# Split weight halves moved into one hand-partitioned SBUF tile; small constants allocated earlier; two attention tail tiles share a tag

A Trainium2 kernel in Tile, reviewed for correctness before it was run.

## The reference

~~~python
import jax, jax.numpy as jnp
from jax import lax
import numpy as np
D_MODEL = 2048
BATCH = 1
SEQ = 512
DEPTH = 1
MEM_LEN = 256
HEAD_DIM = 128
MOBA_HEADS = 8
MOBA_BLOCK = 256
MOBA_TOPK = 3
MOBA_Q_CHUNK = 16
DIL_CONFIGS = ((128, 1), (512, 4), (2048, 16))
DIL_HEADS_PER_GROUP = 4
MEM_HEADS = 4
MEM_HEAD_DIM = 256
ROPE_THETA = 10000.0
RMS_EPS = 1e-6
NEG = -1e30
N_BRANCH = 3
W_A = MOBA_HEADS * HEAD_DIM
W_B_QKV = len(DIL_CONFIGS) * DIL_HEADS_PER_GROUP * HEAD_DIM
W_B_OUT = DIL_HEADS_PER_GROUP * HEAD_DIM
W_M = MEM_HEADS * MEM_HEAD_DIM
IN_SPLITS = (W_A, W_A, W_A, W_A, W_B_QKV, W_B_QKV, W_B_QKV, W_B_OUT, W_M, W_M, N_BRANCH * D_MODEL)
IN_WIDTH = sum(IN_SPLITS)
kernel_name = "hybrid_moba_dilated_memory_gated"
def rms_norm(x, g):
    xf = x.astype(jnp.float32)
    y = xf * lax.rsqrt(jnp.mean(xf * xf, axis=-1, keepdims=True) + RMS_EPS)
    return (y * g.astype(jnp.float32)).astype(x.dtype)
def rope(x):
    S, D = x.shape[1], x.shape[-1]
    half = D // 2
    inv = ROPE_THETA ** (-jnp.arange(half, dtype=jnp.float32) / half)
    ang = jnp.arange(S, dtype=jnp.float32)[:, None] * inv[None, :]
    cos = jnp.cos(ang)[None, :, None, :]
    sin = jnp.sin(ang)[None, :, None, :]
    xf = x.astype(jnp.float32)
    x1, x2 = xf[..., :half], xf[..., half:]
    return jnp.concatenate([x1 * cos - x2 * sin, x2 * cos + x1 * sin], axis=-1).astype(x.dtype)
def moba_attention(q, k, v):
    B, S, H, D = q.shape
    C = MOBA_Q_CHUNK
    nb = -(-S // MOBA_BLOCK)
    s_pad = nb * MOBA_BLOCK
    scale = D ** -0.5
    qh = q.transpose(0, 2, 1, 3)
    pad = ((0, 0), (0, 0), (0, s_pad - S), (0, 0))
    kb = jnp.pad(k.transpose(0, 2, 1, 3), pad).reshape(B, H, nb, MOBA_BLOCK, D)
    vb = jnp.pad(v.transpose(0, 2, 1, 3), pad).reshape(B, H, nb, MOBA_BLOCK, D)
    k_mean = jnp.mean(kb.astype(jnp.float32), axis=3)
    gate = jnp.einsum('bhsd,bhnd->bhsn', qh.astype(jnp.float32), k_mean)
    q_blk = jnp.arange(S) // MOBA_BLOCK
    past = jnp.arange(nb)[None, :] < q_blk[:, None]
    gate = jnp.where(past[None, None], gate, -jnp.inf)
    n_sel = max(1, min(MOBA_TOPK, nb - 1))
    _, sel = lax.top_k(gate, n_sel)
    sel_valid = jnp.arange(n_sel)[None, :] < q_blk[:, None]
    nq = S // C
    qc = qh.reshape(B, H, nq, C, D).transpose(2, 0, 1, 3, 4)
    selc = sel.reshape(B, H, nq, C, n_sel).transpose(2, 0, 1, 3, 4)
    validc = sel_valid.reshape(nq, C, n_sel)
    bi = jnp.arange(B)[:, None, None, None]
    hi = jnp.arange(H)[None, :, None, None]
    def chunk(args):
        c, q_c, sel_c, valid_c = args
        start = c * C
        own = start // MOBA_BLOCK
        k_own = lax.dynamic_index_in_dim(kb, own, axis=2, keepdims=False)
        v_own = lax.dynamic_index_in_dim(vb, own, axis=2, keepdims=False)
        k_sel = kb[bi, hi, sel_c]
        v_sel = vb[bi, hi, sel_c]
        s_sel = jnp.einsum('bhqd,bhqnkd->bhqnk', q_c, k_sel,
                           preferred_element_type=jnp.float32) * scale
        s_sel = jnp.where(valid_c[None, None, :, :, None], s_sel, NEG)
        s_own = jnp.einsum('bhqd,bhkd->bhqk', q_c, k_own,
                           preferred_element_type=jnp.float32) * scale
        q_pos = start + jnp.arange(C)
        k_pos = own * MOBA_BLOCK + jnp.arange(MOBA_BLOCK)
        s_own = jnp.where(k_pos[None, :] <= q_pos[:, None], s_own, NEG)
        s_all = jnp.concatenate([s_sel.reshape(B, H, C, n_sel * MOBA_BLOCK), s_own], axis=-1)
        p = jax.nn.softmax(s_all, axis=-1)
        p_sel = p[..., :n_sel * MOBA_BLOCK].reshape(B, H, C, n_sel, MOBA_BLOCK).astype(v.dtype)
        p_own = p[..., n_sel * MOBA_BLOCK:].astype(v.dtype)
        return (jnp.einsum('bhqnk,bhqnkd->bhqd', p_sel, v_sel)
                + jnp.einsum('bhqk,bhkd->bhqd', p_own, v_own))
    out = lax.map(chunk, (jnp.arange(nq), qc, selc, validc))
    return out.transpose(1, 0, 3, 2, 4).reshape(B, S, H, D)
def dilated_group(q, k, v, window, dilation):
    B, S, H, D = q.shape
    band = window // dilation
    L = S // dilation
    nblk = -(-L // band)
    Lp = nblk * band
    scale = D ** -0.5
    def to_sub(t):
        t = t.reshape(B, L, dilation, H, D).transpose(0, 2, 3, 1, 4)
        t = jnp.pad(t, ((0, 0), (0, 0), (0, 0), (0, Lp - L), (0, 0)))
        return t.reshape(B, dilation, H, nblk, band, D)
    def with_prev(t):
        prev = jnp.concatenate([jnp.zeros_like(t[:, :, :, :1]), t[:, :, :, :-1]], axis=3)
        return jnp.concatenate([prev, t], axis=4)
    qs, ks, vs = to_sub(q), with_prev(to_sub(k)), with_prev(to_sub(v))
    s = jnp.einsum('brhnqd,brhnkd->brhnqk', qs, ks, preferred_element_type=jnp.float32) * scale
    n_i = jnp.arange(nblk)[:, None, None]
    q_i = jnp.arange(band)[None, :, None]
    k_i = jnp.arange(2 * band)[None, None, :] - band
    delta = q_i - k_i
    mask = (delta >= 0) & (delta <= band) & ((n_i > 0) | (k_i >= 0))
    s = jnp.where(mask, s, NEG)
    m = jnp.max(s, axis=-1, keepdims=True)
    p = jnp.exp(s - m)
    l = jnp.sum(p, axis=-1, keepdims=True)
    o = jnp.einsum('brhnqk,brhnkd->brhnqd', p, vs.astype(jnp.float32)) / l
    lse = (m + jnp.log(l))[..., 0]
    o = o.reshape(B, dilation, H, Lp, D)[:, :, :, :L].transpose(0, 3, 1, 2, 4).reshape(B, S, H, D)
    lse = lse.reshape(B, dilation, H, Lp)[:, :, :, :L].transpose(0, 3, 1, 2).reshape(B, S, H)
    return o, lse
def dilated_mixture(q, k, v):
    B, S, _, D = q.shape
    G = len(DIL_CONFIGS)
    qg = q.reshape(B, S, G, DIL_HEADS_PER_GROUP, D)
    kg = k.reshape(B, S, G, DIL_HEADS_PER_GROUP, D)
    vg = v.reshape(B, S, G, DIL_HEADS_PER_GROUP, D)
    outs, lses = [], []
    for g, (window, dilation) in enumerate(DIL_CONFIGS):
        o, lse = dilated_group(qg[:, :, g], kg[:, :, g], vg[:, :, g], window, dilation)
        outs.append(o)
        lses.append(lse)
    w = jax.nn.softmax(jnp.stack(lses, axis=0), axis=0)
    out = jnp.sum(w[..., None] * jnp.stack(outs, axis=0), axis=0)
    return out.astype(v.dtype)
def memory_attention(q, mk, mv):
    scale = q.shape[-1] ** -0.5
    s = jnp.einsum('bshd,bmhd->bhsm', q, mk, preferred_element_type=jnp.float32) * scale
    p = jax.nn.softmax(s, axis=-1).astype(mv.dtype)
    return jnp.einsum('bhsm,bmhd->bshd', p, mv)
def setup_inputs(seed: int = 0) -> dict:
    key = jax.random.key(seed)
    ks = jax.random.split(key, 11)
    f32 = jnp.float32
    x = jax.random.normal(ks[0], (BATCH, SEQ, D_MODEL), f32)
    mem = jax.random.normal(ks[1], (BATCH, MEM_LEN, D_MODEL), f32)
    norm_in_g = 1.0 + 0.05 * jax.random.normal(ks[2], (DEPTH, D_MODEL), f32)
    norm_mem_g = 1.0 + 0.05 * jax.random.normal(ks[3], (D_MODEL,), f32)
    w_in = jax.random.normal(ks[4], (DEPTH, D_MODEL, IN_WIDTH), f32) * D_MODEL ** -0.5
    w_mem_kv = jax.random.normal(ks[5], (DEPTH, D_MODEL, 2 * W_M), f32) * D_MODEL ** -0.5
    w_proj_a = jax.random.normal(ks[6], (DEPTH, W_A, D_MODEL), f32) * W_A ** -0.5
    w_proj_b = jax.random.normal(ks[7], (DEPTH, W_B_OUT, D_MODEL), f32) * W_B_OUT ** -0.5
    w_proj_m = jax.random.normal(ks[8], (DEPTH, W_M, D_MODEL), f32) * W_M ** -0.5
    w_out = jax.random.normal(ks[9], (DEPTH, D_MODEL, D_MODEL), f32) * D_MODEL ** -0.5
    norm_final_g = 1.0 + 0.05 * jax.random.normal(ks[10], (D_MODEL,), f32)
    return {"x": x, "mem": mem, "norm_in_g": norm_in_g, "norm_mem_g": norm_mem_g,
            "w_in": w_in, "w_mem_kv": w_mem_kv, "w_proj_a": w_proj_a, "w_proj_b": w_proj_b,
            "w_proj_m": w_proj_m, "w_out": w_out, "norm_final_g": norm_final_g}
def reference(x, mem, norm_in_g, norm_mem_g, w_in, w_mem_kv, w_proj_a, w_proj_b, w_proj_m,
              w_out, norm_final_g):
    B, S, _ = x.shape
    M = mem.shape[1]
    split_points = [int(p) for p in np.cumsum(IN_SPLITS)[:-1]]
    mem_n = rms_norm(mem, norm_mem_g)
    for layer in range(DEPTH):
        h = rms_norm(x, norm_in_g[layer])
        proj = jnp.einsum('bsd,de->bse', h, w_in[layer])
        (qa, ka, va, za, qb, kb, vb, zb, qm, zm, gates) = jnp.split(proj, split_points, axis=-1)
        qa = rope(qa.reshape(B, S, MOBA_HEADS, HEAD_DIM))
        ka = rope(ka.reshape(B, S, MOBA_HEADS, HEAD_DIM))
        va = va.reshape(B, S, MOBA_HEADS, HEAD_DIM)
        ya = moba_attention(qa, ka, va).reshape(B, S, W_A) * jax.nn.silu(za)
        hb = len(DIL_CONFIGS) * DIL_HEADS_PER_GROUP
        qb = rope(qb.reshape(B, S, hb, HEAD_DIM))
        kb = rope(kb.reshape(B, S, hb, HEAD_DIM))
        vb = vb.reshape(B, S, hb, HEAD_DIM)
        yb = dilated_mixture(qb, kb, vb).reshape(B, S, W_B_OUT) * jax.nn.silu(zb)
        mkv = jnp.einsum('bmd,de->bme', mem_n, w_mem_kv[layer])
        mk, mv = jnp.split(mkv, 2, axis=-1)
        ym = memory_attention(qm.reshape(B, S, MEM_HEADS, MEM_HEAD_DIM),
                              mk.reshape(B, M, MEM_HEADS, MEM_HEAD_DIM),
                              mv.reshape(B, M, MEM_HEADS, MEM_HEAD_DIM)).reshape(B, S, W_M)
        ym = ym * jax.nn.silu(zm)
        g_a, g_b, g_m = jnp.split(jax.nn.sigmoid(gates), N_BRANCH, axis=-1)
        merged = (g_a * jnp.einsum('bse,ed->bsd', ya, w_proj_a[layer])
                  + g_b * jnp.einsum('bse,ed->bsd', yb, w_proj_b[layer])
                  + g_m * jnp.einsum('bse,ed->bsd', ym, w_proj_m[layer]))
        x = x + jnp.einsum('bsd,de->bse', merged, w_out[layer])
    return rms_norm(x, norm_final_g)
_drawn_inputs = setup_inputs
def setup_inputs(seed=0):
    import zlib
    import numpy as np
    out = dict(_drawn_inputs(seed))
    spreads = {}
    factors = {'norm_in_g': 7.58, 'norm_mem_g': 8.0}
    for name, (base, spread) in spreads.items():
        noise = np.random.default_rng([zlib.crc32(name.encode()), seed]).standard_normal(out[name].shape)
        drawn = base * np.exp(spread * noise) if base else spread * noise
        out[name] = __import__('jax').numpy.asarray(drawn.astype(out[name].dtype))
    for name, factor in factors.items():
        out[name] = (out[name] * factor).astype(out[name].dtype)
    return out
~~~

## The kernel before

This version passed the check below.

Parts that the change does not touch are left out, as marked.

~~~python
import math
from contextlib import ExitStack
import numpy as np
import concourse.bass as bass
import concourse.tile as tile
from concourse import mybir
from concourse._compat import with_exitstack
F32 = mybir.dt.float32
F32R = mybir.dt.float32r
AF = mybir.ActivationFunctionType
OP = mybir.AluOpType
AX = mybir.AxisListType
P = 128
S = 512
D = 2048
NK = D // P
MEM = 256
HA = 8
HJ = 4
NEG = -1e30
EPS = 1e-6
SCALE = 128 ** -0.5
SCALE_M = 256 ** -0.5
U_QA, U_KA, U_VA, U_ZA = 0, 8, 16, 24
U_QB, U_KB, U_VB, U_ZB = 32, 44, 56, 68
U_QM, U_ZM, U_G = 72, 80, 88
SLOTS = 25
RAWS = 18
FIRST = 3
EARLY = 6
WBUFS = 3
SCRATCH = 4096
APART = 4
@with_exitstack
def trunk_layer(ctx: ExitStack, tc: tile.TileContext, x, xT, mem, memT, gains, gfin, w_in, w_mem, w_pa, w_pb,
                w_pm, w_out, rope, out):
    nc = tc.nc
    sb = ctx.enter_context(tc.tile_pool(name="sb", bufs=1))
    psum = ctx.enter_context(tc.tile_pool(name="psum", bufs=1, space=bass.MemoryType.PSUM))
    dram = ctx.enter_context(tc.tile_pool(name="dram", bufs=1, space=bass.MemoryType.DRAM))
    def acc_bank():
        return psum.tile([P, 512], F32, name="acc", tag="acc", bufs=4)
    def att_bank():
        return psum.tile([P, 512], F32, name="att", tag="att", bufs=4)
    def slot(name, dt=F32):
        return sb.tile([P, 512], dt, name=name, tag="slot", bufs=SLOTS)
    def wide_tile(name, dt=F32):
        return sb.tile([P, 1024], dt, name=name, tag="raw", bufs=RAWS)
    def small(shape, name):
        return sb.tile(shape, F32, name=name, bufs=2 if len(shape) > 3 else 4)
    ident = sb.tile([P, P + 8], F32, name="ident")[:, :P]
    nc.gpsimd.memset(ident, 0.0)
    nc.gpsimd.affine_select(out=ident, in_=ident, pattern=[[-1, P]], base=0, channel_multiplier=1,
                            compare_op=OP.not_equal, fill=1.0)
    def classes():
        cls = slot("cls")[:, :P]
        nc.gpsimd.iota(cls.rearrange("p (m c) -> p m c", c=4), pattern=[[0, 32], [1, 4]], base=0,
                       channel_multiplier=0, allow_small_or_imprecise_dtypes=True)
        return cls
    clsT = att_bank()
    nc.tensor.transpose(clsT[:, :P], classes(), ident)
    rowc = sb.tile([P, 1], F32, name="rowc")
    nc.vector.tensor_copy(rowc, clsT[:, 0:1])
    gains_sb = sb.tile([P, 2, NK], F32, name="gains_sb")
    nc.scalar.dma_start(gains_sb, gains)
    def weight_tiles(n, at):
        return tuple(sb.tile([P, 1040], F32R, name=name, bufs=WBUFS)[:, at:at + n] for name in ("whi", "wlo"))
    def load_half(src, at):
        raw = sb.tile([P, 1024], F32, name="raw", bufs=RAWS)
        nc.sync.dma_start(raw, src)
        hi, lo = weight_tiles(1024, at)
        nc.scalar.activation(hi, raw, AF.Copy)
        nc.vector.tensor_tensor(lo, raw, hi.bitcast(F32), op=OP.subtract)
        return hi, lo
    def load_unit(src, at=0):
        halves = {}
        def cut(c, n):
            h, c = divmod(c, 1024)
            if h not in halves:
                halves[h] = load_half(src[:, h * 1024:(h + 1) * 1024], at)
            return tuple(w[:, c:c + n] for w in halves[h])
        return cut
    def product(ps, cut, base, act, n):
        hi, lo = act
        for i in range(n):
            whi, wlo = cut(base + i * P, P)
            nc.tensor.matmul(ps, whi, hi[i], start=i == 0, stop=False)
            nc.tensor.matmul(ps, whi, lo[i], start=False, stop=False)
            nc.tensor.matmul(ps, wlo, hi[i], start=False, stop=i == n - 1)
    def primed(src, at=0):
        cut = load_unit(src, at)
        cut(0, P)
        return cut
    def project(cut, follower, act, tokens=S, at=0):
        ps = acc_bank()[:, :tokens]
        cut(1024, P)
        product(ps, cut, 0, act, NK)
        return ps, primed(follower, at)
    def product_rows(cut, units, act, tiles):
        hi, lo = act
        banks = [acc_bank() for _ in tiles]
        for u in range(4):
            now = cut
            now(1024, P)
            cut = primed(units[u]) if units[u] is not None else None
            for b, sl in zip(banks, tiles):
                for k in range(4 * u, 4 * u + 4):
                    whi, wlo = now(k % 4 * 512, 512)
                    nc.tensor.matmul(b, hi[k][:, sl], whi, start=k == 0, stop=False)
                    nc.tensor.matmul(b, hi[k][:, sl], wlo, start=False, stop=False)
                    nc.tensor.matmul(b, lo[k][:, sl], whi, start=False, stop=k == NK - 1)
        return banks, cut
    def copied(bank, name, scale=1.0):
        t = slot(name)
        nc.scalar.activation(t, bank, AF.Copy, scale=scale)
        return t
    def times(bank, row, name):
        t = slot(name)
        nc.vector.tensor_tensor(t, bank, row, op=OP.mult)
        return t
    def split_scaled(bank, name, scale):
        hi, lo = slot(name + "h", F32R), slot(name + "l", F32R)
        nc.scalar.activation(hi, bank, AF.Copy, scale=scale)
        nc.vector.scalar_tensor_tensor(lo, bank, scale, hi.bitcast(F32), op0=OP.mult, op1=OP.subtract)
        return hi, lo
    def triple(ps, a, b, start=True, stop=True):
        nc.tensor.matmul(ps, a[0], b[0], start=start, stop=False)
        nc.tensor.matmul(ps, a[0], b[1], start=False, stop=False)
        nc.tensor.matmul(ps, a[1], b[0], start=False, stop=stop)
    def cut(parts, *at):
        return tuple(p[at] for p in parts)
    def split(t, parts=None):
        hi, lo = parts or (slot("shi", F32R), slot("slo", F32R))
        nc.scalar.activation(hi, t, AF.Copy)
        nc.vector.tensor_tensor(lo, t, hi.bitcast(F32), op=OP.subtract)
        return hi, lo
    ones = sb.tile([P, P], F32, name="ones")
    nc.gpsimd.memset(ones, 1.0)
    eps = sb.tile([P, 4], F32, name="eps")
    nc.gpsimd.memset(eps, EPS)
    def rstd(ss, more):
        shape = [P, ss.shape[1]]
        ms, inv, r = small(shape, "ms"), small(shape, "inv"), small(shape, "r")
        nc.vector.scalar_tensor_tensor(ms, ss, 1.0 / D, more, op0=OP.mult, op1=OP.add)
        nc.vector.reciprocal(inv, ms)
        nc.scalar.activation(r, inv, AF.Sqrt)
        if shape[1] == 1:
            nc.vector.scalar_tensor_tensor(inv, r, ms, r, op0=OP.mult, op1=OP.mult)
        else:
            nc.vector.tensor_tensor(inv, r, r, op=OP.mult)
            nc.vector.tensor_tensor(inv, inv, ms, op=OP.mult)
        nc.vector.tensor_scalar(inv, inv, -0.5, 1.5, op0=OP.mult, op1=OP.add)
        nc.vector.tensor_tensor(r, r, inv, op=OP.mult)
        return r
    class Rows:
        def __init__(self, rows, cols, w, gain, parts):
            self.rows, self.cols, self.w, self.gain, self.parts = rows, cols, w, gain, parts
            self.squared, self.sums = 0, sb.tile([P, 4, 4], F32, name=f"sums{w}")[:, :2, :w // P]
            self.raw, self.hi, self.lo = [], [], []
        def load(self):
            n = len(self.raw)
            if self.w < S:
                t = slot("traw")
            else:
                if n % 2 == 0:
                    self.two = wide_tile("xraw")
                t = self.two[:, n % 2 * 512:(n % 2 + 1) * 512]
            self.raw.append(t)
            nc.sync.dma_start(t, self.cols[:, n * 512:(n + 1) * 512])
        def cut(self):
            w, per = self.w, 512 // self.w
            k0 = len(self.hi)
            raw = self.raw[k0 // per]
            hi, lo = self.parts(k0 // per)
            for i in range(per):
                g = self.gain[:, k0 + i:k0 + i + 1]
                sl = slice(i * w, (i + 1) * w)
                nc.scalar.activation(hi[:, sl], raw[:, sl], AF.Copy, scale=g)
                nc.vector.scalar_tensor_tensor(lo[:, sl], raw[:, sl], g, hi[:, sl].bitcast(F32), op0=OP.mult,
                                               op1=OP.subtract)
                self.hi.append(hi[:, sl])
                self.lo.append(lo[:, sl])
        def square(self):
            n = self.squared
            self.squared += 1
            t = wide_tile("rows")
            nc.sync.dma_start(t, self.rows[n // 2 * P:(n // 2 + 1) * P, n % 2 * 1024:(n % 2 + 1) * 1024])
            def use():
                nc.scalar.activation(t, t, AF.Square, accum_out=self.sums[:, n % 2, n // 2:n // 2 + 1])
            return use
        def scales(self, name):
            n = self.w // P
            col = sb.tile([P, n], F32, name=name + "col")
            row = slot(name + "row")[:, :self.w]
            ss = small([P, n], "ss")
            nc.vector.tensor_tensor(ss, self.sums[:, 0], self.sums[:, 1], op=OP.add)
            nc.vector.tensor_copy(col, rstd(ss, eps[:, :n]))
            bank = att_bank()[:, :self.w]
            for t in range(n):
                diag = sb.tile([P, P], F32, name="diag", bufs=1)
                nc.vector.tensor_scalar(diag, ident, col[:, t:t + 1], None, op0=OP.mult)
                nc.tensor.matmul(bank[:, t * P:(t + 1) * P], ones, diag, start=True, stop=True)
            nc.vector.tensor_copy(row, bank)
            return col, row
    whole = [slice(t * P, (t + 1) * P) for t in range(S // P)]
    strided = [slice(r, S, 4) for r in range(4)]
    def silu_rows(ps):
        y = times(ps, hrow, "y")
        nc.scalar.activation(y, y, AF.Silu)
        return y
    held = [sb.tile([P, 2, 512], F32R, name=f"kept{i}") for i in range(NK)]
    kept = [(t[:, 0, :], t[:, 1, :]) for t in held]
    xrows = Rows(x, xT, S, gains_sb[:, 0, :], lambda k: kept[k])
    hT = xrows.hi, xrows.lo
    first = [acc_bank() for _ in range(FIRST)]
    def load_piece(src):
        raw = sb.tile([P, 512], F32, name="raw", tag="raw", bufs=RAWS)
        nc.sync.dma_start(raw, src)
        return raw
    def cut_piece(raw):
        hi, lo = weight_tiles(512, 0)
        nc.scalar.activation(hi, raw, AF.Copy)
        nc.vector.tensor_tensor(lo, raw, hi.bitcast(F32), op=OP.subtract)
        return hi, lo
    squares = []
    for c in range(4):
        for i, ps in enumerate(first):
            if 3 * c + i >= 3:
                squares.append(xrows.square() if len(squares) < 8 else None)
            if 3 * c + i >= 4:
                (squares[3 * c + i - 4] or (lambda: None))()
            if c == 3 and i == FIRST - 1:
                hcol, hrow = xrows.scales("h")
            raw = load_piece(w_in[U_ZM + i][:, c * 512:(c + 1) * 512])
            if i == 0:
                for kk in range(4):
                    xrows.load()
            whi, wlo = cut_piece(raw)
            for kk in range(4):
                if i == 0:
                    xrows.cut()
                k = 4 * c + kk
                sl = slice(kk * P, (kk + 1) * P)
                nc.tensor.matmul(ps, whi[:, sl], hT[0][k], start=k == 0, stop=False)
                nc.tensor.matmul(ps, whi[:, sl], hT[1][k], start=False, stop=False)
                nc.tensor.matmul(ps, wlo[:, sl], hT[0][k], start=False, stop=k == NK - 1)
    zdram = dram.tile([8, P, 512], F32, name="zdram")
    def normalize(k):
        h = xrows.raw[k]
        nc.vector.scalar_tensor_tensor(h, h, gains_sb[:, 0, k:k + 1], hrow, op0=OP.mult, op1=OP.mult)
    mrows = Rows(mem, memT, MEM, gains_sb[:, 1, :], lambda k: (slot("thi", F32R), slot("tlo", F32R)))
    for c in range(4):
        mrows.load()
    wcut = primed(w_in[U_ZM + FIRST])
    for i in range(EARLY):
        if i >= FIRST:
            ps, wcut = project(wcut, w_in[U_ZM + i + 1] if i < EARLY - 1 else w_mem[0], hT,
                               at=0 if i < EARLY - 1 else APART)
            first.append(ps)
            uses = [mrows.square() for _ in range(2 if i < EARLY - 1 else 0)]
# ... lines 261 to 264 left out
            for use in uses:
                use()
            for k in range(*((0, 5), (5, 11), (11, NK))[i - FIRST]):
                normalize(k)
        nc.gpsimd.dma_start(zdram[i], silu_rows(first[i]))
    mT = mrows.hi, mrows.lo
    T = {f: [] for f in ("T1", "T2", "T3")}
    def forms(k):
        g0, g1 = xrows.raw[k], xrows.raw[8 + k]
        b11, b12, b21, b22 = g0[:, :256], g0[:, 256:], g1[:, :256], g1[:, 256:]
        u, v = slot("u"), sb.tile([P, 256], F32, name="halft", tag="halft", bufs=4)
# ... lines 276 to 293 left out
    mkd = dram.tile([4, P, 512], F32, name="mkd")
    mvd = dram.tile([4, P, 512], F32, name="mvd")
    for m in range(8):
        if m % 2 == 0:
            t = slot("mk")
        ps, wcut = project(wcut, w_mem[m + 1], mT, MEM, APART if m < 7 else 0)
        if m == 0:
            mcol, mrow = mrows.scales("m")
        else:
            forms(m - 1)
        nc.vector.tensor_tensor(t[:, m % 2 * MEM:(m % 2 + 1) * MEM], ps, mrow, op=OP.mult)
        if m % 2:
            nc.gpsimd.dma_start(mkd[m // 2], t)
# ... lines 307 to 311 left out
    def half_tile(name):
        return sb.tile([P, 256], F32, name=name, tag="halft", bufs=4)
# ... lines 314 to 330 left out
    class Pair:
# ... lines 332 to 335 left out
        def begin(self):
            if not self.begun:
                self.begun = True
                next(self.todo)
# ... lines 340 to 347 left out
        def steps(self):
            u1, u2 = self.units
            a11, a21, s = quarter(u1, 0), quarter(u2, 0), quarter(u2, 1)
            p1 = parts_1024(a11, APART)
            nc.vector.tensor_tensor(s, a21, s, op=OP.add)
            yield 0
            a12 = quarter(u1, 1)
            p5 = parts_1024(s, APART)
            x = acc_bank()[:, :256]
            seven(x, p1, "B11", start=True)
# ... lines 358 to 360 left out
            yield 1
            p6 = parts_1024(s, APART)
            y = acc_bank()[:, :256]
            seven(y, p5, "T1", start=True)
            nc.vector.tensor_tensor(a21, a21, a11, op=OP.add)
            d = half_tile("hd")
            nc.scalar.copy(d, y)
            yield 2
            p2 = parts_1024(a12, APART)
            seven(x, p6, "T2")
            nc.vector.tensor_tensor(s, s, a12, op=OP.add)
            b = half_tile("hb")
            nc.scalar.copy(b, x)
            yield 3
            q7 = parts_1024(a21, APART)
            z = acc_bank()[:, :256]
            seven(z, p2, "B21", start=True, stop=True)
            g1 = self.g1 = slot("g1")
            nc.vector.tensor_tensor(g1[:, :256], z, a, op=OP.add)
            yield 4
            q3 = parts_1024(s, APART)
            a22 = quarter(u2, 1)
            seven(x, q7, "T3")
            g2 = self.g2 = slot("g2")
            nc.vector.scalar_tensor_tensor(g2[:, 256:], x, -1.0, d, op0=OP.mult, op1=OP.subtract)
            if self.f2 != AF.Copy:
                nc.scalar.activation(g2[:, 256:], g2[:, 256:], self.f2)
            yield 5
            p4 = parts_1024(a22, APART)
            seven(y, q3, "B22", stop=True)
            nc.vector.tensor_tensor(g1[:, 256:], y, b, op=OP.add)
            if self.f1 != AF.Copy:
                nc.scalar.activation(g1, g1, self.f1)
            yield 6
            if self.follower:
                self.follower.begin()
            seven(x, p4, "T4", stop=True)
            nc.scalar.activation(g2[:, :256], x, self.f2, scale=-1.0)
            yield 7
    def queue(pairs):
        for one, two in zip(pairs, pairs[1:]):
            one.follower = two
        return pairs
    def fetched(src, name):
        t = slot(name)
        nc.gpsimd.dma_start(t, src)
        return t
    cos, sin = slot("cos"), slot("sin")
    for i, t in enumerate((cos, sin)):
        nc.sync.dma_start(t, rope[:, i, :])
    def rotate(g, done, by_residue=False):
        t1, t2 = slot("t1"), slot("t2")
        def first():
            nc.vector.tensor_tensor(t1, g, cos, op=OP.mult)
            nc.vector.tensor_tensor(t2[0:64], g[64:128], sin[64:128], op=OP.mult)
        def second():
            nc.vector.tensor_tensor(t2[64:128], g[0:64], sin[0:64], op=OP.mult)
            r = t1
            if by_residue:
                r = slot("qk")
                nc.vector.tensor_tensor(r.rearrange("p (r i) -> p i r", r=4),
                                        t1.rearrange("p (i r) -> p i r", r=4),
                                        t2.rearrange("p (i r) -> p i r", r=4), op=OP.add)
            else:
                nc.vector.tensor_tensor(t1, t1, t2, op=OP.add)
            done(r)
        later.extend((first, second))
    def queries(h):
        return Pair(U_QM + 2 * h, U_QM + 2 * h + 1)
    def query_parts(pr):
        return [split(g) for g in (pr.g1, pr.g2)]
    def turned(pr):
        qk = []
        for g in (pr.g1, pr.g2):
            rotate(g, lambda r: qk.append(split(r)))
        return qk
    def turn_values(pr, h, last):
        bank = att_bank()
        for i in range(4):
            nc.tensor.transpose(bank[:, i * P:(i + 1) * P], pr.g1[:, i * P:(i + 1) * P], ident)
        hi, lo = slot("vh", F32R), slot("vl", F32R)
        nc.scalar.activation(hi[:, :384], bank[:, :384], AF.Copy)
        nc.vector.tensor_tensor(lo[:, :384], bank[:, :384], hi[:, :384].bitcast(F32), op=OP.subtract)
        nc.scalar.copy(last, bank[:, 384:])
        return [cut((hi, lo), every, slice(i * P, (i + 1) * P)) for i in range(3)] + [last]
    def third(h):
        return sb.tile([P, P], F32, name="v3", bufs=2)
    ydram = dram.tile([16, P, 512], F32, name="ydram")
    def kept_y(y, at, stay):
        if stay:
            return lambda: y
        nc.gpsimd.dma_start(ydram[at], y)
        return lambda: fetched(ydram[at], "yf")
    pairs_m = [queries(h) for h in range(4)] + [Pair(U_ZM + 6, U_ZM + 7, AF.Silu, AF.Silu)]
    pairs_a = [(Pair(U_QA + h, U_KA + h), Pair(U_VA + h, U_ZA + h, f2=AF.Silu)) for h in range(HA)]
    pairs_b = [[Pair(U_QB + 4 * g + j, U_KB + 4 * g + j) for g in range(3)]
               + [Pair(U_VB + j, U_VB + 4 + j), Pair(U_VB + 8 + j, U_ZB + j, f2=AF.Silu)] for j in range(HJ)]
    gates = [[Pair(u + i, u + 8 + i, AF.Sigmoid, AF.Sigmoid) for u in (U_G + 32, U_G, U_G + 16)]
             for i in range(8)]
    queue(pairs_m + list(pairs_a[0]))
    queue([p for two in pairs_a[1:] for p in two] + pairs_b[0][:2])
    queue(pairs_b[0][2:] + [p for five in pairs_b[1:] for p in five] + gates[0][:2])
    queue(gates[0][2:] + [p for three in gates[1:] for p in three])
    def act_later(y):
        parts, tiles = [], [f() for f in y[:2]]
        def one():
            n = len(parts)
            if n + 2 < len(y):
                tiles.append(y[n + 2]())
            parts.append(split(tiles[n]))
        later.extend([one] * len(y))
        return parts
    for g in range(2):
        banks, wcut = product_rows(wcut, [w_mem[8 + 4 * g + u] if 4 * g + u < 8 else None for u in range(1, 5)],
                                   mT, whole[:2])
        if g == 0:
            forms(7)
        else:
            pairs_m[0].begin()
        for t, b in enumerate(banks):
            nc.gpsimd.dma_start(mvd[2 * g + t], copied(b, "mv", mcol[:, t:t + 1]))
    coming = [query_parts(pairs_m[h].run()) for h in range(2)]
    yM = []
    for h in range(4):
        q = coming.pop(0)
        mk = split(fetched(mkd[h], "mkr"))
        ps = []
        for pair in range(2):
            s = att_bank().rearrange("p (t k) -> p t k", t=2)
            for t in range(2):
                for c in range(2):
                    a = 2 * pair + t
                    triple(s[:, t, :], cut(q[c], every, slice(a * P, (a + 1) * P)),
                           cut(mk, every, slice(c * MEM, (c + 1) * MEM)), start=c == 0, stop=c == 1)
            nm = small([P, 2], "nm")
            nc.vector.tensor_reduce(nm, s, axis=AX.X, op=OP.max, negate=True)
            nc.vector.tensor_scalar(nm, nm, SCALE_M, None, op0=OP.mult)
            l = small([P, 2], "l")
            p = slot("p").rearrange("p (t k) -> p t k", t=2)
            for t in range(2):
                nc.scalar.activation(p[:, t, :], s[:, t, :], AF.Exp, bias=nm[:, t:t + 1],
                                     scale=SCALE_M, accum_out=l[:, t:t + 1])
            nc.vector.reciprocal(l, l)
            for t in range(2):
                nc.scalar.activation(p[:, t, :], p[:, t, :], AF.Copy, scale=l[:, t:t + 1])
            ps.append(p)
        filler = pairs_m[h + 2] if h < 3 else pairs_a[0][0]
        filler.run(2)
        mvr = slot("mvr")
        for kb in range(2):
            nc.sync.dma_start(mvr[:, kb * 256:(kb + 1) * 256],
                              mvd[2 * (h // 2) + kb][:, (h % 2) * 256:(h % 2 + 1) * 256])
        mv = split(mvr)
        banks = [att_bank() for _ in range(2)]
        for i in range(8):
            nc.tensor.transpose(banks[i // 4][:, i % 4 * P:(i % 4 + 1) * P],
                                ps[i % 4 // 2][:, i % 2, i // 4 * P:(i // 4 + 1) * P], ident)
        pT = [split(b) for b in banks]
        filler.run(3)
        if h < 3:
            zs = [fetched(zdram[2 * h + c], "z") for c in range(2)]
        os = []
        for c in range(2):
            o = att_bank()
            for kb in range(2):
                col = kb * 256 + c * P
                triple(o, cut(mv, every, slice(col, col + P)), pT[kb], start=kb == 0, stop=kb == 1)
            os.append(o)
        filler.run()
        if h < 2:
            coming.append(query_parts(filler))
        elif h == 2:
            last_z = [filler.g1, filler.g2]
        else:
            zs = last_z
            qk = turned(filler)
        for c in range(2):
            nc.vector.tensor_tensor(zs[c], os[c], zs[c], op=OP.mult)
            yM.append(kept_y(zs[c], 2 * h + c, h == 3))
        if h == 3:
            first_w = load_unit(w_pm[0])
            actM = act_later(yM)
            values = pairs_a[0][1].run(6)
            first_w(0, P)
            values.run()
            flush()
            v = turn_values(values, 0, third(0))
            z = values.g2
    projected = dram.tile([3 * NK, P, 512], F32, name="projected")
    def project_branch(b, y, w_proj, w):
        n = len(y)
        act = tuple(zip(*y))
        per = 16 // n
        for dt in range(NK):
            if dt and dt % per == 0:
                w = load_unit(w_proj[dt // per])
            ps = acc_bank()
            product(ps, w, (dt % per) * n * P, act, n)
            nc.gpsimd.dma_start(projected[b * NK + dt], copied(ps, "pr"))
            if later:
                later.pop(0)()
    project_branch(0, actM, w_pm, first_w)
    def turn_b(pr, g):
        two = []
        for t in (pr.g1, pr.g2):
            rotate(t, two.append, g > 0)
        return two
    def turn_values_b(g, group):
        bank = att_bank()
        for i in range(4):
            nc.tensor.transpose(bank[:, i * P:(i + 1) * P], g[:, (strided if group else whole)[i]], ident)
        return copied(bank, "vB")
    wide = slot("wide")
    nc.gpsimd.memset(wide, 0.0)
    nc.gpsimd.affine_select(out=wide, in_=wide, pattern=[[-1, S]], base=384, channel_multiplier=1,
                            compare_op=OP.is_ge, fill=NEG)
    yA = []
    for h in range(HA):
        q, k = qk
        ss = []
        filler = pairs_a[h + 1][0] if h < HA - 1 else pairs_b[0][0]
        filler.begin()
        for i in range(4):
            n = (i + 1) * P
            s_ps = att_bank()
            over = max(n, 256)
            triple(s_ps[:, :over], cut(q, every, slice(i * P, n)), cut(k, every, slice(0, over)))
            s = slot("s")
            ss.append(s)
            nc.vector.scalar_tensor_tensor(s[:, :n], s_ps[:, :n], SCALE, wide[:, S - n:], op0=OP.mult,
                                           op1=OP.add)
            nm = small([P, 2], "nm")
            nc.vector.tensor_reduce(nm[:, 0:1], s[:, :n], axis=AX.X, op=OP.max, negate=True)
            nc.scalar.activation(s[:, :n], s[:, :n], AF.Exp, bias=nm[:, 0:1], accum_out=nm[:, 1:2])
            nc.vector.reciprocal(nm[:, 1:2], nm[:, 1:2])
            nc.scalar.activation(s[:, :n], s[:, :n], AF.Copy, scale=nm[:, 1:2])
            if i % 2:
                filler.run(1)
        filler.run(1)
        pT = []
        def transposed(kb):
            at = slice(kb * P, S)
            tp = att_bank()
            for i in range(kb, 4):
                nc.tensor.transpose(tp[:, i * P:(i + 1) * P], ss[i][:, kb * P:(kb + 1) * P], ident)
            if kb < 3:
                hi, lo = slot("ph", F32R), slot("pl", F32R)
                nc.scalar.activation(hi[:, at], tp[:, at], AF.Copy)
                nc.vector.tensor_tensor(lo[:, at], tp[:, at], hi[:, at].bitcast(F32), op=OP.subtract)
                pT.append((hi[:, at], lo[:, at]))
            else:
                p = sb.tile([P, P], F32, name="p", bufs=2)
                nc.scalar.copy(p, tp[:, at])
                pT.append(p)
        for kb in range(4):
            transposed(kb)
        filler.run(3)
        o = att_bank()
        triple(o, v[0], pT[0], start=True, stop=False)
        for kb in (1, 2):
            triple(o[:, kb * P:], v[kb], pT[kb], start=False, stop=False)
        nc.tensor.matmul(o[:, 3 * P:], v[3], pT[3], start=False, stop=True)
        filler.run()
        nc.vector.tensor_tensor(z, o, z, op=OP.mult)
        yA.append(kept_y(z, h, h >= HA - 2))
        if h < HA - 1:
            qk = turned(filler)
            values = pairs_a[h + 1][1].run()
            flush()
            v = turn_values(values, h + 1, third(h + 1))
            z = values.g2
        else:
            coming = [turn_b(filler, 0)]
            first_w = load_unit(w_pa[0])
            actA = act_later(yA)
            pairs_b[0][1].run(6)
            first_w(0, P)
            pairs_b[0][1].run()
            flush()
            coming.append(turn_b(pairs_b[0][1], 1))
    project_branch(1, actA, w_pa, first_w)
    band = slot("band").rearrange("p (a b c) -> p a b c", a=2, b=2)
    nc.gpsimd.memset(band, 0.0)
    for t in range(2):
        nc.gpsimd.affine_select(out=band[:, t, 0, :], in_=band[:, t, 0, :], pattern=[[1, P]], base=0,
                                channel_multiplier=-1, compare_op=OP.is_ge, fill=NEG)
        nc.gpsimd.affine_select(out=band[:, t, 1, :], in_=band[:, t, 1, :], pattern=[[-1, P]], base=0,
                                channel_multiplier=1, compare_op=OP.is_ge, fill=NEG)
    combs = slot("combs").rearrange("p (a b c) -> p a b c", a=2, b=2)
    nc.gpsimd.memset(combs, 0.0)
    for t in range(2):
        for g in range(2):
            nc.gpsimd.affine_select(out=combs[:, t, g, :], in_=combs[:, t, g, :], pattern=[[-1, P]], base=0,
                                    channel_multiplier=1, compare_op=OP.is_ge, fill=NEG)
    cls = classes()
    nc.vector.tensor_scalar(cls, cls, rowc, NEG, op0=OP.not_equal, op1=OP.mult)
    for t in range(2):
        nc.vector.tensor_tensor(combs[:, t, 1, :], combs[:, t, 1, :], cls, op=OP.min)
    yB = []
    nat = dict(pattern="(a p) c -> p a c", a=4)
    res = dict(pattern="(i r) c -> i r c", r=4)
    def view(t, order):
        d = dict(order)
        return t.rearrange(d.pop("pattern"), **d)
    def others(j):
        first, second = (p.run() for p in pairs_b[j][3:])
        return ([turn_values_b(t, g) for g, t in enumerate((first.g1, first.g2, second.g1))], second.g2)
    coming.append(turn_b(pairs_b[0][2].run(), 2))
    vB, z = others(0)
    flush()
    sigs = {}
    for j in range(HJ):
        qs, ks = zip(*coming)
        coming = []
        st = small([P, 2, 2, 4, 2], "st")
        pb = {}
        for grp in range(2):
            for pair in range(2):
                s_ps = att_bank()
                lo = P if grp == 0 and pair == 0 else 0
                for t in range(2):
                    a = 2 * pair + t
                    sl = slice(a * P, (a + 1) * P)
                    if grp:
                        for g in (1, 2):
                            c = 256 * t + P * (g - 1)
                            nc.tensor.matmul(s_ps[:, c:c + P], qs[g][:, sl], ks[g][:, sl], start=True,
                                             stop=True)
                    elif a == 0:
                        nc.tensor.matmul(s_ps[:, P:256], qs[0][:, sl], ks[0][:, sl], start=True, stop=True)
                    else:
                        nc.tensor.matmul(s_ps[:, 256 * t:256 * (t + 1)], qs[0][:, sl],
                                         ks[0][:, (a - 1) * P:(a + 1) * P], start=True, stop=True)
# ... lines 694 to 704 left out
            scratch = dram.tile([S, 2], F32, name="scratch", bufs=4)
# ... lines 706 to 728 left out
        for grp in range(2):
            pTs = []
            for pair in range(2):
# ... lines 732 to 738 left out
                for b in range(lo, 4):
                    nc.tensor.transpose(tp[:, b * P:(b + 1) * P], pf[:, b * P:(b + 1) * P], ident)
                pT = slot("pTb")
                nc.scalar.copy(pT[:, lo * P:], tp[:, lo * P:])
# ... lines 743 to 772 left out
    project_branch(2, actB, w_pb, first_w)
    merged = [None] * NK
    M = {f: [None] * 8 for f in ("T1", "T2", "T3")}
    M.update({f: T[f] for f in ("B11", "T4", "B21", "B22")})
    waiting = dram.tile([NK, P, 512], F32, name="waiting")
    waiting3 = dram.tile([2, P, 1024], F32, name="waiting3")
# ... lines 779 to 834 left out
    parts = sb.tile([P, 4, 4], F32, name="parts")
    early = sb.tile([P, 4], F32, name="early")
    rows_done = dram.tile([4, 2, P, 512], F32, name="rows_done")
# ... lines 838 to 860 left out
    def prepare(n):
        if n < len(work) and n not in ready:
            f, i = work[n]
            raw = f(i)
            raw, after = raw if isinstance(raw, tuple) else (raw, None)
            if n < len(work) - 4:
                ready[n] = parts_1024(raw)
# ... lines 868 to 922 left out
    for i in range(8):
        pair = (i, 8 + i)
        for n, b in enumerate((0, 1, 2)):
            prs = [fetched(projected[b * NK + dt], "pj") for dt in pair]
            done = gates[i][n]
            if i == 7 and n == 2:
# ... lines 929 to 1039 left out
def kernel(**inputs):
# ... lines 1041 to 1046 left out
    arrays = {
        "x": a["x"][0],
        "xT": a["x"][0].T.reshape(NK, P, S).transpose(1, 0, 2).reshape(P, NK * S),
        "mem": a["mem"][0],
        "memT": a["mem"][0].T.reshape(NK, P, MEM).transpose(1, 0, 2).reshape(P, NK * MEM),
        "gains": np.stack([a["norm_in_g"][0].reshape(NK, P).T, a["norm_mem_g"].reshape(NK, P).T], axis=1),
        "gfin": a["norm_final_g"],
        "w_in": _in_units(w, []),
# ... lines 1055 to 1063 left out
    for name, v in arrays.items():
        v = np.ascontiguousarray(v)
        feeds[f"in_{name}"] = v
        args.append(nc.dram_tensor(f"in_{name}", v.shape, mybir.dt.from_np(v.dtype), kind="ExternalInput").ap())
    out = nc.dram_tensor("out_dram", (S, D), F32, kind="ExternalOutput").ap()
# ... lines 1069 to 1073 left out
~~~

## The change

The high and low parts of each weight half used to rotate through two pooled tags. They now live in one tile, `wparts`, which `weight_tiles` divides into six chunks and hands out in a ring of `WBUFS` turns, so that every part starts at a chosen column: a multiple of 128, or 24 past one where `APART` is asked for. The small constants are allocated first and without padding, so the larger tiles start at regular addresses. To pay for the larger weight tile, the last value block and the last probability block of the first attention share a two-slot tag.

~~~diff
--- before.py
+++ after.py
@@ -29,9 +29,9 @@
 FIRST = 3
 EARLY = 6
 WBUFS = 3
 SCRATCH = 4096
-APART = 4
+APART = 24
 @with_exitstack
 def trunk_layer(ctx: ExitStack, tc: tile.TileContext, x, xT, mem, memT, gains, gfin, w_in, w_mem, w_pa, w_pb,
                 w_pm, w_out, rope, out):
     nc = tc.nc
@@ -47,9 +47,13 @@
     def wide_tile(name, dt=F32):
         return sb.tile([P, 1024], dt, name=name, tag="raw", bufs=RAWS)
     def small(shape, name):
         return sb.tile(shape, F32, name=name, bufs=2 if len(shape) > 3 else 4)
-    ident = sb.tile([P, P + 8], F32, name="ident")[:, :P]
+    gains_sb = sb.tile([P, 2, NK], F32, name="gains_sb")
+    rowc = sb.tile([P, 1], F32, name="rowc")
+    eps = sb.tile([P, 4], F32, name="eps")
+    sums = {w: sb.tile([P, 2, w // P], F32, name=f"sums{w}") for w in (S, MEM)}
+    ident = sb.tile([P, P], F32, name="ident")
     nc.gpsimd.memset(ident, 0.0)
     nc.gpsimd.affine_select(out=ident, in_=ident, pattern=[[-1, P]], base=0, channel_multiplier=1,
                             compare_op=OP.not_equal, fill=1.0)
     def classes():
@@ -58,14 +62,21 @@
                        channel_multiplier=0, allow_small_or_imprecise_dtypes=True)
         return cls
     clsT = att_bank()
     nc.tensor.transpose(clsT[:, :P], classes(), ident)
-    rowc = sb.tile([P, 1], F32, name="rowc")
     nc.vector.tensor_copy(rowc, clsT[:, 0:1])
-    gains_sb = sb.tile([P, 2, NK], F32, name="gains_sb")
     nc.scalar.dma_start(gains_sb, gains)
+    split_weights, turns = [], [0]
     def weight_tiles(n, at):
-        return tuple(sb.tile([P, 1040], F32R, name=name, bufs=WBUFS)[:, at:at + n] for name in ("whi", "wlo"))
+        if not split_weights:
+            split_weights.append(sb.tile([P, 1088 * 2 * WBUFS], F32R, name="wparts"))
+        i = turns[0] % WBUFS
+        turns[0] += 1
+        begins = []
+        for c in (i, WBUFS + i):
+            b = c // 2 * 2176 + c % 2 * 1024
+            begins.append(b + at if c % 2 == 0 or at else b + 128)
+        return tuple(split_weights[0][:, b:b + n] for b in begins)
     def load_half(src, at):
         raw = sb.tile([P, 1024], F32, name="raw", bufs=RAWS)
         nc.sync.dma_start(raw, src)
         hi, lo = weight_tiles(1024, at)
@@ -135,9 +146,8 @@
         nc.vector.tensor_tensor(lo, t, hi.bitcast(F32), op=OP.subtract)
         return hi, lo
     ones = sb.tile([P, P], F32, name="ones")
     nc.gpsimd.memset(ones, 1.0)
-    eps = sb.tile([P, 4], F32, name="eps")
     nc.gpsimd.memset(eps, EPS)
     def rstd(ss, more):
         shape = [P, ss.shape[1]]
         ms, inv, r = small(shape, "ms"), small(shape, "inv"), small(shape, "r")
@@ -154,9 +164,9 @@
         return r
     class Rows:
         def __init__(self, rows, cols, w, gain, parts):
             self.rows, self.cols, self.w, self.gain, self.parts = rows, cols, w, gain, parts
-            self.squared, self.sums = 0, sb.tile([P, 4, 4], F32, name=f"sums{w}")[:, :2, :w // P]
+            self.squared, self.sums = 0, sums[w]
             self.raw, self.hi, self.lo = [], [], []
         def load(self):
             n = len(self.raw)
             if self.w < S:
@@ -443,9 +453,9 @@
         nc.vector.tensor_tensor(lo[:, :384], bank[:, :384], hi[:, :384].bitcast(F32), op=OP.subtract)
         nc.scalar.copy(last, bank[:, 384:])
         return [cut((hi, lo), every, slice(i * P, (i + 1) * P)) for i in range(3)] + [last]
     def third(h):
-        return sb.tile([P, P], F32, name="v3", bufs=2)
+        return sb.tile([P, P], F32, name="v3", tag="tail", bufs=2)
     ydram = dram.tile([16, P, 512], F32, name="ydram")
     def kept_y(y, at, stay):
         if stay:
             return lambda: y
@@ -608,9 +618,9 @@
                 nc.scalar.activation(hi[:, at], tp[:, at], AF.Copy)
                 nc.vector.tensor_tensor(lo[:, at], tp[:, at], hi[:, at].bitcast(F32), op=OP.subtract)
                 pT.append((hi[:, at], lo[:, at]))
             else:
-                p = sb.tile([P, P], F32, name="p", bufs=2)
+                p = sb.tile([P, P], F32, name="p", tag="tail", bufs=2)
                 nc.scalar.copy(p, tp[:, at])
                 pT.append(p)
         for kb in range(4):
             transposed(kb)
~~~

## The check

The check is the build for the chip, then a run in the instruction-level simulator with its race detector on. The run must end, and the outputs must be finite and agree with the reference within bounds. The ways it can end:

A. it passes
B. a data race: two accesses to the same memory (SBUF, PSUM or DRAM) that nothing orders, a PSUM bank conflict among them
C. a semaphore race: a wait that different increments can meet, or an increment or clear that is not ordered with a wait and can change what the wait sees
D. deadlock or hang: instructions wait on each other for ever, whether the build finds the cycle, the simulator stops, or the run times out
E. NaN or inf turns up in an output or on the way
F. wrong values: finite, but they differ from the reference by more than the check allows
G. a read of memory that was never written or still holds another tile's data, or an access out of bounds
H. the build refuses the kernel: no space, an operand or instruction that the hardware rules do not allow, or a check of the builder such as low-precision accumulation
I. the chip stops the program with an error

## The review, before the run

**Ring geometry.** With stride 2176 per pair of chunks, an even chunk covers [0, 1024) at offset 0 or [24, 1048) with `APART`. An odd chunk covers [1152, 2176) or [1048, 2072). No even range meets an odd range, mixed offsets included, and no range passes 2176. The last chunk, c = 5, ends at 4352 + 1152 + 1024 = 6528, exactly `1088 * 2 * WBUFS`. Turn i uses chunks i and 3 + i, so the three turns are disjoint. The 512-wide pieces fit as well.

**Ordering.** `wparts` is one tile that is never reallocated. ACT writes hi, VectorE writes lo and PE reads both. A new turn overlaps all eight 128-column reads of the turn three earlier, even where the offset changes from 0 to 24. The write-after-read edges therefore follow from the access history.

**Live range.** This is the real change of meaning. A pooled tile could be held until a reader traced late. In the ring, a read traced after the third following `weight_tiles` call gets new data. The visible code holds:
- `cut_piece`: consumed at once.
- `project`: halves t and t+1 are read before `primed(follower, at)` takes t+2.
- `product_rows`: `now` holds t and t+1, and `primed(units[u])` takes t+2 before the matmuls. That is exactly three, and the next `now(1024, P)` overwrites t after its reads.
- `Pair.steps`: the next part is made before `seven` reads the current one, so two are live. `self.follower.begin()` before the read of `p4` also gives two.
- `first_w(0, P)` between `run(6)` and `run()`: `p4` plus one. The queues end there, so no follower adds a third.
- `project_branch`: one half after another.

The final stage (`prepare`, `ready[n] = parts_1024(raw)`) is only partly shown. A lookahead of two is safe; three would give wrong values. The last four items take another path, which suggests that the depth was counted.

**Tag `tail`.** First writes go v3(0), p(0), v3(1), p(1) and so on. The matmul `v[3], pT[3]` reads both and is traced before `third(h + 1)` is written. At most two are live against `bufs=2`, with equal shape and dtype, so there is no slot cycle.

**Space.**
- The weight tile grows from 6 × 4160 = 24960 to 26112 bytes per partition, which is +1152.
- The shared tag gives back 1024, `ident` 32 and the two `sums` about 64 to 80. The net is +16 to +32 bytes.
- The Trainium skill's page "SBUF — State Buffer" gives 224 KiB active per partition less the DMA scratch. If `SCRATCH` sets that to 4096, 225280 bytes remain.
- The visible tiles came to about 224640 before the change, leaving a few hundred bytes for hidden small tiles. This is tight, but a shortage of 32 bytes would be a coincidence.

**Small moves.**
- `sums[w]` is [P, 2, 4] or [P, 2, 2]. The writes `[:, n % 2, n // 2:n // 2 + 1]` fill all 8 or all 4 entries before `scales` reads them.
- `eps`, `rowc` and `gains_sb` are still written before use.
- `ident` as a whole tile is passed as `ones` already is.

**Alignment and dtype.** An offset of 24 fp32 is 96 bytes. The same skill page asks only for a multiple of the element size. `hi.bitcast(F32)` works on a slice as before.

**Uninitialised reads.** Every weight slice read was written whole in its turn. The gap columns are never read.

**Numerics.** The arithmetic is unchanged.

Least trust: the lookahead in the final `prepare` stage against three ring turns, then the SBUF total.

Chances: A 75%, B 2%, C 1%, D 4%, E 1%, F 6%, G 2%, H 8%, I 1%.

Forecast: A

## The result

The version passed the check. It also gave the right result on a Trainium2 chip.

## An earlier try

An earlier version of this change gave wrong values:

~~~text
output 0 (1, 512, 2048): relative error 1.740e-01 (under 2e-2 is asked for); farthest at (0, 300, 946): -1.922174334526062 for 0.2632305324077606
~~~

From that version to this one:

~~~diff
--- before.py
+++ after.py
@@ -62,22 +62,26 @@
                        channel_multiplier=0, allow_small_or_imprecise_dtypes=True)
         return cls
     clsT = att_bank()
     nc.tensor.transpose(clsT[:, :P], classes(), ident)
     nc.vector.tensor_copy(rowc, clsT[:, 0:1])
     nc.scalar.dma_start(gains_sb, gains)
     split_weights, turns = [], [0]
     def weight_tiles(n, at):
         if not split_weights:
-            split_weights.append(sb.tile([P, 2 * WBUFS * 1024 + APART], F32R, name="wparts"))
+            split_weights.append(sb.tile([P, 1088 * 2 * WBUFS], F32R, name="wparts"))
         i = turns[0] % WBUFS
         turns[0] += 1
-        return tuple(split_weights[0][:, c * 1024 + at:c * 1024 + at + n] for c in (i, WBUFS + i))
+        begins = []
+        for c in (i, WBUFS + i):
+            b = c // 2 * 2176 + c % 2 * 1024
+            begins.append(b + at if c % 2 == 0 or at else b + 128)
+        return tuple(split_weights[0][:, b:b + n] for b in begins)
     def load_half(src, at):
         raw = sb.tile([P, 1024], F32, name="raw", bufs=RAWS)
         nc.sync.dma_start(raw, src)
         hi, lo = weight_tiles(1024, at)
         nc.scalar.activation(hi, raw, AF.Copy)
         nc.vector.tensor_tensor(lo, raw, hi.bitcast(F32), op=OP.subtract)
         return hi, lo
     def load_unit(src, at=0):
         halves = {}
@@ -444,19 +448,19 @@
         bank = att_bank()
         for i in range(4):
             nc.tensor.transpose(bank[:, i * P:(i + 1) * P], pr.g1[:, i * P:(i + 1) * P], ident)
         hi, lo = slot("vh", F32R), slot("vl", F32R)
         nc.scalar.activation(hi[:, :384], bank[:, :384], AF.Copy)
         nc.vector.tensor_tensor(lo[:, :384], bank[:, :384], hi[:, :384].bitcast(F32), op=OP.subtract)
         nc.scalar.copy(last, bank[:, 384:])
         return [cut((hi, lo), every, slice(i * P, (i + 1) * P)) for i in range(3)] + [last]
     def third(h):
-        return sb.tile([P, P], F32, name="v3", bufs=2)
+        return sb.tile([P, P], F32, name="v3", tag="tail", bufs=2)
     ydram = dram.tile([16, P, 512], F32, name="ydram")
     def kept_y(y, at, stay):
         if stay:
             return lambda: y
         nc.gpsimd.dma_start(ydram[at], y)
         return lambda: fetched(ydram[at], "yf")
     pairs_m = [queries(h) for h in range(4)] + [Pair(U_ZM + 6, U_ZM + 7, AF.Silu, AF.Silu)]
     pairs_a = [(Pair(U_QA + h, U_KA + h), Pair(U_VA + h, U_ZA + h, f2=AF.Silu)) for h in range(HA)]
     pairs_b = [[Pair(U_QB + 4 * g + j, U_KB + 4 * g + j) for g in range(3)]
@@ -609,19 +613,19 @@
             tp = att_bank()
             for i in range(kb, 4):
                 nc.tensor.transpose(tp[:, i * P:(i + 1) * P], ss[i][:, kb * P:(kb + 1) * P], ident)
             if kb < 3:
                 hi, lo = slot("ph", F32R), slot("pl", F32R)
                 nc.scalar.activation(hi[:, at], tp[:, at], AF.Copy)
                 nc.vector.tensor_tensor(lo[:, at], tp[:, at], hi[:, at].bitcast(F32), op=OP.subtract)
                 pT.append((hi[:, at], lo[:, at]))
             else:
-                p = sb.tile([P, P], F32, name="p", bufs=2)
+                p = sb.tile([P, P], F32, name="p", tag="tail", bufs=2)
                 nc.scalar.copy(p, tp[:, at])
                 pT.append(p)
         for kb in range(4):
             transposed(kb)
         filler.run(3)
         o = att_bank()
         triple(o, v[0], pT[0], start=True, stop=False)
         for kb in (1, 2):
             triple(o[:, kb * P:], v[kb], pT[kb], start=False, stop=False)
~~~

## Which parts matter

Each of these was run through the same check:

- the change without its part at lines 33 to 33 (from `APART = 4`) of the kernel before: passed the check
- the change without its part at lines 62 to 67 (from `rowc = sb.tile([P, 1], F32, name="rowc")`) of the kernel before: was refused by the build ("IndexError: slice (Some(24), Some(1048), None) for dimension 1 is out of range [0, 1040] for [128, 1040] /   line 84, in cut: halves[h] = load_half(src[:, h * 1024:(h + 1) * 1024], at) /   line 75, in load_half: hi, lo = weight_tiles(1024, at)")
- the change without its part at lines 447 to 612 (from `return sb.tile([P, P], F32, name="v3", bufs=2)`) of the kernel before: was refused by the build ("ValueError: Not enough space for pool "sb" with 220.78125 kb per partition, max_allocated=0 in MemoryType.SB. There was 219.8740234375 kb per partition left /   Pool allocated at kernel.py:38 /   line 1080, in kernel: trunk_layer(tc, *args, out)")

## Why

**Chunk layout.** This is what the earlier try decides. That try put chunk c at `c * 1024 + at`. With `at` = 24, chunk c covers [1024c + 24, 1024c + 1048). Chunk c + 1 at offset 0 starts at 1024c + 1024, so the two share 24 columns.

As far as the shown lines tell, there is a place where this does harm. `first_w(0, P)` is called between `run(6)` and `run()`. By the marks in `steps`, `p4 = parts_1024(a22, APART)` is then already split, and `seven(x, p4, "T4", stop=True)` comes later. `first_w` comes from `load_unit(w_pm[0])` or `load_unit(w_pa[0])`, with `at=0`, and takes the next turn.

- From turn 0 to 1 or 1 to 2, the new hi and lo begin on the last 24 columns of p4's hi and lo.
- From turn 2 to 0, p4's hi in chunk 2 ends at 3096. The new lo in chunk 3 starts at 3072.

All accesses lie in one tile, so the order follows the trace: write, overwrite, read. Nothing races. The read gets finite numbers of another weight, which fits the reported relative error of 1.740e-01.

The present lines use a stride of 2176 per pair and `b + at if c % 2 == 0 or at else b + 128`. Even chunks cover [0, 1024) or [24, 1048). Odd chunks cover [1152, 2176) or [1048, 2072). No even range meets an odd one in any mix, and the last chunk ends at 6528, the width of `wparts`.

The other difference from the earlier try is `tag="tail"`. The run without it is refused for space and so does not test values, but sharing those slots moves no weight range, so the layout carries the repair.

**Ring depth.** A part survives two further turns. `product_rows` uses exactly three: two halves of `now` and one from `primed(units[u])`. The later `now(1024, P)` overwrites the oldest half only after its matmuls are traced. One more call ahead of those matmuls would give wrong values (not run).

**Column width.** Without the hunk that brings `wparts`, the old 1040-column tiles stay. The build refuses `slice (Some(24), Some(1048), None)`, because 24 + 1024 is 1048. With `APART = 4` the new layout also passes, so 24 itself is not needed for correctness.

**Tag `tail`.** In code order, the v3 of a head is written first and its p second. `nc.tensor.matmul(o[:, 3 * P:], v[3], pT[3]` then reads both, and `third(h + 1)` follows. Two slots suffice. With `bufs=1`, p would wait for v3, whose last reader needs p, so nothing would move (not run).

**Space.** Without the tag the pool asks for 220.78125 kb, and 219.8740234375 kb are left. That is 226080 bytes against 225151. Sharing two 512-byte slots saves 1024, so by this count this version needs 225056 and 95 bytes remain. By the same count, ninety-six more bytes would have been refused (not run).

**Not settled.** The bodies of `parts_1024`, `seven` and `run`, and most of the final stage, are left out. Which reads spoiled the earlier output is therefore not pinned. The final stage may mix offsets as well, and the `first_w` places need not account for all of the error.

## On a chip

The result states that this version also gave the right result on a Trainium2 chip, so correctness there is not left to the simulator alone. Nothing shown tells how fast it ran or what the offset of 24 columns does for the chip.

## The review in hindsight

The forecast was right. The deciding step was "No even range meets an odd range, mixed offsets included", worked out with both offsets for both kinds of chunk. The earlier try's layout lacks exactly that property.

The review also listed the place where a mixed pair is live: "`first_w(0, P)` between `run(6)` and `run()`: `p4` plus one". It only counted turns there. It did not say that p4 sits at offset 24 while the new half sits at 0, which is why the new half has to begin at least 24 columns further on; the layout uses 128.

The space estimate was looser than the facts. It took 225280 bytes as a conditional limit, while the tool message gives 225151. It called a shortage of 32 bytes a coincidence, and the margin counted from the tool message is 95 bytes. The 1024 bytes given back by the shared tag fit the runs, which ask for a saving of at least 929; no run shows the net growth of 16 to 32 bytes.

Its least trusted place, the lookahead of the final stage, lies mostly in lines left out and held.

## What to carry to other kernels

When pooled tiles become hand-cut ranges of one tile, write out each range as begin and end for every offset in use. Compare neighbours with different offsets, the wrap of the ring included. A dependency tracker orders such an overlap and reports nothing, so the result can be finite wrong values. Then count how many turns pass between a part's write and its last read, and add up the bytes per partition, since here the build fits with 95 bytes to spare by the count above.
